# A change to a kernel

A Trainium2 kernel in raw Bass. Each change is traced through the code before it is run; then its result is given, and at the end why.

## The inputs

From the reference program:

~~~python
D_MODEL = 1024
BATCH = 1
SEQ = 256
DEPTH = 2
CHUNK = 64
Q_BLOCK = 128
MLA_HEADS = 8
MLA_NOPE = 64
MLA_ROPE = 32
MLA_V = 64
Q_LORA = 384
KV_LORA = 256
ROPE_THETA = 10000.0
SB_HEADS = 8
SB_DIM = 64
C_HEADS = 16
C_DIM = 64
LEFT_CHUNKS = 8
BAND = (LEFT_CHUNKS + 1) * CHUNK
REL_CLIP = 256
D_FF = -(-8 * D_MODEL // (3 * 256)) * 256
EVEN_IN = Q_LORA + KV_LORA + MLA_ROPE + 3 * SB_HEADS * SB_DIM
MIX_EVEN = MLA_HEADS * MLA_V + SB_HEADS * SB_DIM
MIX_ODD = C_HEADS * C_DIM
N_EVEN = (DEPTH + 1) // 2
N_ODD = DEPTH // 2
RMS_EPS = 1e-6
DEPTH_2 = 1
HEAD_DIM = 64
W_BR = D_MODEL // 2
N_BRANCH = 3
H_A = W_BR // HEAD_DIM
MOBA_BLOCK = 256
MOBA_TOPK = 3
MOBA_QCHUNK = 32
DIL_PAIRS = ((128, 1), (512, 4), (2048, 16))
N_DIL = len(DIL_PAIRS)
H_B = W_BR // HEAD_DIM
DIL_QCHUNK = 64
H_C = W_BR // HEAD_DIM
KV_C = 2
SWA_WINDOW = 128
N_BUCKETS = 32
REL_MAX_DIST = 2048
H_TOT = H_A + N_DIL * H_B + H_C
OFF_A = 0
OFF_B = H_A
OFF_C = H_A + N_DIL * H_B
EPS = 1e-6
def setup_inputs(seed=0):
    out = dict(first_inputs(seed))
    for name, value in second_inputs(seed + 1).items():
        if name != "x":
            out[name + "_2"] = value
    return out
def setup_inputs(seed=0):
    import zlib
    import numpy as np
    out = dict(_drawn_inputs(seed))
    spreads = {}
    factors = {'ev_g_cq': 8.0,
     'ev_g_ckv': 6.355,
     'od_rel_bias': 4.66,
     'ln_g_2': 8.0,
     'qk_g_2': 8.0,
     'sinks_2': 189.834,
     'rel_bias_2': 2.863}
    for name, (base, spread) in spreads.items():
        noise = np.random.default_rng([zlib.crc32(name.encode()), seed]).standard_normal(out[name].shape)
        drawn = base * np.exp(spread * noise) if base else spread * noise
        out[name] = __import__('jax').numpy.asarray(drawn.astype(out[name].dtype))
    for name, factor in factors.items():
        out[name] = (out[name] * factor).astype(out[name].dtype)
    return out
~~~

## The kernel

This version passes the check below. Parts that the changes do not touch are left out, as marked.

~~~python
import math
from contextlib import ExitStack
import numpy as np
import concourse.bass as bass
from concourse import mybir
P = 128
TB = 2
S = TB * P
D = 1024
KT = D // P
FF = 2816
FT = 256
# ... lines 13 to 37 left out
        self.bank = 0
# ... lines 39 to 43 left out
def build_program(nc, x, w_in0, w_uq, w_ukv, w_out0, w_qkv, rel_band, w_out1, w_gate, w_up, w_down, g_final,
# ... lines 45 to 51 left out
    with ctx:
        def sb(name, shape, dt=f32):
# ... lines 54 to 59 left out
        oT_hi = sb("oT_hi", [P, KT, S], f32r)
        oT_lo = sb("oT_lo", [P, KT, S], f32r)
# ... lines 62 to 68 left out
        prT = sb("prT", [P, 2, 2, 384])
# ... lines 70 to 73 left out
        m_chunk = sb("m_chunk", [P, S])
# ... lines 75 to 90 left out
        flat_bias = bias[:, :, :, :].rearrange("p a b c -> p (a b c)")
        flat_heads = heads[:, :, :, :].rearrange("p a b c -> p (a b c)")
# ... lines 93 to 102 left out
        keeps = [flat_bias[:, 768 * i:768 * i + 768].rearrange("p (j c) -> p j c", j=2) for i in range(2)]
        sticks = [flat_bias[:, 768 * i:768 * i + 768].rearrange("p (j c) -> p j c", j=2) for i in (2, 3)]
        kT_mla = flat_bias[:, 4352:6400].rearrange("p (t c) -> p t c", t=4)
        k_rot = flat_bias[:, 6400:6464].rearrange("p (b c) -> p b c", b=TB)
        cq = flat_bias[:, 6528:7296].rearrange("p (b c) -> p b c", b=TB)
        ckv = flat_bias[:, 7296:7808].rearrange("p (b c) -> p b c", b=TB)
        q_mla = flat_heads[:, 0:1536].rearrange("p (b n c) -> p b n c", b=TB, c=MLA_QK)
        k_mla = flat_heads[:, 1536:3072].rearrange("p (b n c) -> p b n c", b=TB, c=MLA_QK)
        v_mla = flat_heads[:, 3072:4096].rearrange("p (b c) -> p b c", b=TB)
        window_kvs = flat_bias[:, 5632:6144].rearrange("p (b c) -> p b c", b=TB)
        swish = flat_bias[:, 2048:5120].rearrange("p (i b c) -> p i b c", i=3, b=TB)
        branch_out = flat_logit[:, 0:1024].rearrange("p (b c) -> p b c", b=TB)
        rot_t = flat_heads[:, 4096:4608].rearrange("p (b n c) -> p b n c", b=TB, c=32)
        m_strict = flat_heads[:, 4608:4864]
        head_outs = [heads[:, 0:TB, 32 + 4 * i:36 + 4 * i, :].rearrange("p t n d -> p t (n d)") for i in range(2)]
        window_outs = [flat_bias[:, c0:c0 + 2 * S].rearrange("p (t c) -> p t c", t=2) for c0 in (5120, 6400)]
        ones = flat_heads[:, 4864:5120]
        onehot = flat_heads[0:32, 1792:1792 + REL]
        rel_f = flat_heads[0:40, 0:REL]
        dist_m = flat_heads[0:40, 384:384 + REL]
        thin = flat_heads[0:40, 1024:1024 + P]
        acc = [ctx.enter_context(nc.psum_tensor(f"acc{i}", [P, 512], f32)) for i in range(4)]
        pair_ps = ctx.enter_context(nc.psum_tensor("pair_ps", [P, 2, 512], f32))
        turn_ps = ctx.enter_context(nc.psum_tensor("turn_ps", [P, 2, 512], f32))
        qkT_ps, out_ps = acc[2], acc[3][:, :]
        turn_banks = [turn_ps[:, 0, :], turn_ps[:, 1, :]]
        pair_banks = [pair_ps[:, 0, :], pair_ps[:, 1, :]]
        acc_banks = [acc[0][:, :], acc[1][:, :]]
        stream_banks = {norm: pair_banks + ([acc[0][:, :], acc[2][:, :]] if norm in (FFN0, FFN1) else turn_banks)
                        for norm in (MIX0, FFN0, MIX1, FFN1, LN2)}
        quarters = [(0, 0), (1, 0), (0, 1), (1, 1)]
        input_banks = [(acc[2][:, :], 0, 1), (pair_banks[0], 1, 1), (pair_banks[1], 2, 2), (turn_banks[0], 4, 2),
                       (turn_banks[1], 6, 2)]
        qk_banks = pair_banks + turn_banks
        side_banks = [acc[2][:, :], acc[3][:, :]]
        mla_banks = [pair_banks[0], pair_banks[1], side_banks[0], pair_banks[0], pair_banks[1],
                     turn_banks[0], turn_banks[1], turn_banks[0]]
# ... lines 140 to 145 left out
        v_tiles = [[qkv[:, 2, blk, :].rearrange("p (t c) -> p t c", t=4) for blk in range(TB)],
                   [bias[:, 2, 0:4, P:S], bias[:, 3, 3:7, P:S]]]
        def logit_tile(kind, t):
            return turn_ps if kind != "mla" and t % 2 else pair_ps
        def prob_tile(kind, t):
            return pair_ps if (kind in groups and t % 2) or (kind, t) == ("band", 5) else turn_ps
        def out_bank(kind, t):
# ... lines 153 to 162 stand in the diff
        ident_full = sem("ident_full")
        gains_full = sem("gains_full")
        row_full = [sem(f"row_full{i}") for i in range(3)]
# ... lines 166 to 175 left out
        unit_used = sem("unit_used")
        blk0_done = sem("blk0_done")
        acc_read = sem("acc_read")
        turned = sem("turned")
# ... lines 180 to 199 left out
        prT_act = sem("prT_act")
        prT_dve = sem("prT_dve")
# ... lines 202 to 204 left out
        out_read = sem("out_read")
# ... lines 206 to 239 left out
        def since(e, s, v):
            if isinstance(v, int) and v <= 0:
                return
            e.wait_ge(s, v)
        def key_cols(blk):
            return (slice(0, 128), slice(128, 256)) if blk == 0 else (slice(128, 384), slice(0, 256))
        def back(cols):
            return slice(S - cols.stop, S - cols.start)
# ... lines 248 to 343 left out
        def _(pool):
# ... lines 345 to 358 left out
            pool.dma_start(class_rows[:, P - 1:S - 1], thin[16:32, :]).then_inc(rel_stored, 16)
# ... lines 360 to 374 left out
            for g in range(2, 4):
                pool.wait_ge(unit_used, FFN_UNITS[1] + 2 + 7 * g)
                pool.dma_start(bias[:, g, :, 0:P], bass.AP(class_rows.tensor, 8 * (g - 2) * (S - 1),
                                                           [[1, P], [S - 1, 8], [1, P]])).then_inc(bias_full[g], 16)
# ... lines 379 to 390 left out
        def _(pe):
# ... lines 392 to 466 left out
            def turn(tile, nkt, banks):
                for k in range(nkt):
# ... lines 469 to 471 left out
                    if k % 2 or k == nkt - 1:
                        done.then_inc(turned, 1)
                        n.bank = n.bank + 1
            def turn_part(norm, blk, part):
                for kt in range(4 * part, 4 * part + 4):
                    c0 = (kt % 2) * S + blk * P
                    done = transpose(stream_banks[norm][kt // 2][:, c0:c0 + P], h[:, blk, P * kt:P * kt + P], ident[:, :])
                    if blk == 1 and kt % 2:
                        done.then_inc(turned, 1)
# ... lines 481 to 483 left out
            def turn_input():
# ... lines 485 to 487 left out
                for blk in range(TB):
                    pe.wait_ge(x_loaded[blk], 16)
                    for bank, kt0, m in input_banks:
# ... lines 491 to 493 left out
                        if blk == 1:
                            done.then_inc(turned, 1)
# ... lines 496 to 544 left out
            def logits(kind, t, pair0, turn0):
                if kind in groups:
                    if t < 2:
                        pe.wait_ge(qkT_read, turn0 + (2, 4)[t])
                    if t == 2:
                        pe.wait_ge(prT_act, pair0 + 2)
                        pe.wait_ge(prT_dve, pair0 + 2)
                else:
                    pe.wait_ge(qkT_read, turn0 + (t + 1))
                    if kind in copied_ahead:
                        if t % 2 == 0:
                            since(pe, logit_read, pair0 + t - 1)
                        if t in copied_ahead[kind]:
                            pe.wait_ge(prT_act, pair0 + copied_ahead[kind][t])
                            pe.wait_ge(prT_dve, pair0 + copied_ahead[kind][t])
                    else:
                        since(pe, logit_read, pair0 + t)
                for j in range(2):
                    if kind == "mla":
                        q, k = [tile[0:MLA_QK, t, S * j:S * j + S] for tile in (qkT, kT_mla)]
                    else:
                        q, k = [qkT[HD * j:HD * j + HD, t % 4, S * i:S * i + S] for i in range(2)]
# ... lines 567 to 572 left out
            def turn_probs(kind, t, pair0):
                if kind == "mla" or kind == "band":
# ... lines 575 to 579 left out
                elif kind in read_ahead and t in read_ahead[kind]:
                    pe.wait_ge(logit_read, pair0 + read_ahead[kind][t])
                else:
                    since(pe, prT_act, pair0 + t)
                    since(pe, prT_dve, pair0 + t)
                for j in range(2):
                    for i in range(prob_width(kind) // P):
                        done = transpose(prob_tile(kind, t)[:, j, P * i:P * i + P],
# ... lines 588 to 594 left out
            def values(kind, t, pair0, v_tile=v_tiles[0]):
                pe.wait_ge(prT_act, pair0 + (t + 1))
                pe.wait_ge(prT_dve, pair0 + (t + 1))
                bank = out_bank(kind, t)
                if kind in groups:
# ... lines 600 to 617 stand in the diff
                pe.wait_ge(out_copied, pair0 + 2 * (half + 1) - 16)
                pe.wait_ge(out_read, pair0 + 2 * half)
                for t in range(2):
                    for blk in range(TB):
                        done = transpose(acc[2][:, S * t + P * blk:S * t + P * blk + P], outs[half][:, t, P * blk:P * blk + P],
# ... lines 623 to 634 left out
            def project(widths, middle, end, classes=False):
# ... lines 636 to 638 left out
                x_hi, x_lo = (oT_hi, oT_lo) if classes else (uT_hi, uT_lo)
# ... lines 640 to 648 left out
            def first_turns(qk, pairs=None):
                if pairs is not None:
                    pe.wait_ge(prT_act, pairs)
                    pe.wait_ge(prT_dve, pairs)
# ... lines 653 to 655 left out
            def sort_scales():
                pe.wait_ge(row_scale, 6)
                for i in range(TB):
                    for blk in range(TB):
                        done = mm(acc[2][HD * blk:HD * blk + HD, TB * i:TB * i + TB], ident[:, i:P:TB], norms[:, LN2, 5, :],
                                  start=True, stop=True, skip_group_check=True)
                done.then_inc(scale_sorted, 1)
            def project_and_attend(kind, copied, following, v_tile, v_before, kind_before, qk=None, classes=False):
# ... lines 664 to 674 left out
                def end(s):
# ... lines 676 to 683 left out
                    if s == 2:
                        two_logits(kind, 2, pair0, turn0)
                        pe.wait_ge(acc_read, copied)
# ... lines 687 to 699 left out
            def project_last_and_attend(kind, copied, v_tile, v_before):
# ... lines 701 to 707 left out
                def end(s):
# ... lines 709 to 714 left out
                    if s == 2:
                        two_logits(kind, 2, pair0, turn0)
                        pe.wait_ge(acc_read, copied)
# ... lines 718 to 725 left out
            def gates_and_attend(kind, qk, copied, closing, kind_before, v_before):
                pair0, turn0 = n.pair, n.turn
                def middle(s):
# ... lines 729 to 734 left out
                    if s == 3:
                        two_logits(kind, 2, pair0, turn0)
                        pe.wait_ge(acc_read, copied)
# ... lines 738 to 743 left out
                def end(s):
                    if s == 0:
                        pe.wait_ge(prT_act, pair0)
                        pe.wait_ge(prT_dve, pair0)
# ... lines 748 to 760 left out
            def halves(x_hi, x_lo, kts, width, first, last, between):
                def run(blk):
                    for step in between[blk]:
                        step()
                chunk_unit(x_hi, x_lo, kts, width, first, last, run)
            def chunk_of(width, *between):
                for i, k0 in enumerate((0, 4)):
                    halves(uT_hi, uT_lo, range(k0, k0 + 4), width, k0 == 0, k0 == 4, between[2 * i:2 * i + 2])
            def output_piece(kt0, i, blk, halves=(0, 1), first=False, last=False):
# ... lines 770 to 773 left out
                for k, kt in enumerate((kt0, kt0 + 1)):
                    xh, xl = oT_hi[:, kt, tokens(blk)], oT_lo[:, kt, tokens(blk)]
                    for j, (xp, wp) in enumerate(((xh, wh), (xh, wl), (xl, wh))):
                        for half in halves:
                            done = mm(acc[2 * blk + half][:, :], xp, wp[:, k, 512 * half:512 * half + 512],
                                      start=first and k == 0 and j == 0, stop=last and k == 1 and j == 2)
                return done
            def band_mixer():
                pair0, turn0, copied = n.pair, n.turn, 2 * n.chunk
# ... lines 783 to 788 stand in the diff
                def logs(t):
                    return lambda: logits("band", t, pair0, turn0)
                def probs(t):
                    return lambda: turn_probs("band", t, pair0)
                def vals(t):
                    def run():
                        pe.wait_ge(acc_read, copied + (6 if t < 4 else 12))
                        values("band", t, pair0)
                    return run
                none = ()
# ... lines 799 to 822 stand in the diff
                output_piece(4, 2, 1).then_inc(unit_used, 1)
                n.pair = pair0 + 8
                pe.wait_ge(out_read, n.pair)
                closing_unit(6, 3, FFN1)
            def first_mixer():
# ... lines 828 to 831 left out
                def stick_turns(t0, copied):
                    def run():
                        pe.wait_ge(acc_read, copied)
# ... lines 835 to 844 left out
                    return lambda: turn_probs("sb", t, 0)
                def sb_values(t):
                    def run():
# ... lines 848 to 853 stand in the diff
                    turn(lambda k, blk: cq[:, blk, P * k:P * k + P], 3, side_banks)
                def turn_ckv():
                    pe.wait_ge(acc_read, 8)
                    pe.wait_ge(qkT_read, 3)
                    turn(lambda k, blk: ckv[:, blk, P * k:P * k + P], 2, side_banks)
                def turn_queries(t):
                    def run():
                        if t < 2:
                            pe.wait_ge(qk_ready, 1)
                            pe.wait_ge(logit_read, 4)
                        turn_mla(q_mla, t, t)
                    return run
                def turn_keys(t):
                    pe.wait_ge(acc_read, 16 if t < 2 else 18)
# ... lines 868 to 874 left out
                def out_piece(i, blk, halves=(0, 1), first=False, last=False):
                    return output_piece(order[i], i, blk, halves, first, last)
                none = ()
                unit_in_parts(0, [(k, 1, first_lo, k + 1) for k in range(3)] + [(3, 1, lo_done, 1)])
                unit_in_parts(4, [(0, 2, first_lo, 4), (2, 2, lo_done, 2)], distances)
                n.chunk = n.chunk + 1
                chunk_of(384, none, (stick_turns(0, 2),), (sb_logits(0), sb_logits(1)), none)
                chunk_of(512, none, none, (turn_cq,), (sb_probs(0),))
# ... lines 883 to 905 stand in the diff
                turn_keys(3)
                logits("mla", 2, 4, 8)
                out_piece(1, 0, (1,))
# ... lines 909 to 918 left out
                pe.wait_ge(out_read, 6)
# ... lines 920 to 926 left out
                pe.wait_ge(out_read, 8)
                closing_unit(2, 3, FFN0)
            def swiglu(norm):
# ... lines 930 to 941 left out
                def turn_hidden(c):
                    pe.wait_ge(u_ready, n0 + c + 1)
                    since(pe, turned_lo, b0 + c)
                    turn(lambda k, blk: hid[:, blk, P * k:P * k + P], 2, turn_banks)
# ... lines 946 to 953 left out
                def last_step(c):
# ... lines 955 to 960 left out
                    for k in range(2):
                        if k == 1:
                            turn_hidden(c)
                        xh, xl = oT_hi[:, k, tokens(1)], oT_lo[:, k, tokens(1)]
# ... lines 965 to 1003 left out
            for i in range(3):
                if i:
                    turn_branch(i, turn_banks)
                for half in range(2):
# ... lines 1008 to 1010 left out
                    if step == 1:
                        pe.wait_ge(out_read, n.pair)
# ... lines 1013 to 1018 left out
            pe.wait_ge(acc_read, n.chunk * 2 - 2)
            pe.wait_ge(turned_lo, n.bank)
            proj_half((4, 5), 0, True, False)
            pe.wait_ge(acc_read, n.chunk * 2)
# ... lines 1023 to 1030 left out
        def _(act):
# ... lines 1032 to 1045 left out
            def round_unit(ahead=2, width=UNIT):
# ... lines 1047 to 1049 left out
                activation(w_hi[:, slot, 0:width], w_raw[:, slot, 0:width], ACT.Copy).then_inc(hi_done, 1)
            def raw_target(n, ahead):
                return n.raw_base + ((n.raw_local + ahead) // RING + 1) * 32
            def slot_step(width=UNIT, ahead_exists=True):
                if ahead_exists:
                    round_unit(2, width)
                next_slot()
# ... lines 1057 to 1063 left out
            def split_banks(dst, kt0, nkt, banks, norm=None):
                for k0 in range(0, nkt, 2):
                    m = min(2, nkt - k0)
                    act.wait_ge(turned, n.bank + 1)
                    if norm is None:
                        done = activation(dst[:, kt0 + k0:kt0 + k0 + m, :].rearrange("p k t -> p (k t)"),
                                          banks[k0 // 2][:, 0:m * S], ACT.Copy)
                    else:
                        for k in range(k0, k0 + m):
                            c = GAIN_COL[norm] + k + (kt0 if norm not in (CQ, CKV) else 0)
                            done = activation(dst[:, kt0 + k, :], banks[k0 // 2][:, (k - k0) * S:(k - k0 + 1) * S],
                                              ACT.Copy, scale=gain_T[:, c:c + 1])
# ... lines 1076 to 1107 left out
            def copy_block(blk, copies):
# ... lines 1109 to 1114 left out
                done.then_inc(acc_read, 1)
# ... lines 1116 to 1121 left out
            def plain(dst, width=512, banks=acc[0:2]):
                return lambda blk: [(dst(blk), banks[blk][:, 0:width], ACT.Copy, scale_of(blk))]
            def copy_pair(t):
                bank = qk_banks[t]
                act.wait_ge(qkT_done, n.turn + 1)
                activation(qkT[:, t, 0:S], bank[:, 0:S], ACT.Copy, scale=g_now[:, 0:1])
                activation(qkT[:, t, S:2 * S], bank[:, S:2 * S], ACT.Copy,
                           scale=g_now[:, 1:2]).then_inc(qkT_read, 1)
                n.turn = n.turn + 1
            def keep_odds(t):
# ... lines 1132 to 1134 left out
                since(act, prob_done, t - 1)
# ... lines 1136 to 1144 left out
                        done = activation(pr[:, j, cols], pr[:, j, cols], ACT.Exp,
                                          bias=negmax8[:, blk, head], accum_out=total8[:, blk, head])
                done.then_inc(prob_done, 1)
# ... lines 1148 to 1160 stand in the diff
                later = None
                for done in chunks:
                    for _ in range(2):
# ... lines 1164 to 1168 left out
                        if 2 <= s:
                            activation(parted(oT_hi, s - 2), in_turn(uT_hi, s - 2).bitcast(f32), ACT.Copy).then_inc(parted_hi, 1)
                        s += 1
                    later = done()
            def copy_outputs(kind, half, pair0, outs):
                act.wait_ge(out_done, pair0 + 2 * (half + 1))
                dst, src = outs[half], acc[3][:, :].rearrange("p (t c) -> p t c", t=2)
                if kind == "classes":
                    dst, src = outs[half].rearrange("p t (i c) -> p t c i", c=TB), acc[3][:, :].rearrange("p (t c i) -> p t c i", t=2, c=TB)
                activation(dst, src, ACT.Copy).then_inc(out_copied, 2)
            def group_gains(gains):
                link(activation(g_now[:, :], g_col[:, gains:gains + 2], ACT.Copy))
# ... lines 1181 to 1282 left out
            def heads_copy(half):
                def run(blk):
                    dst = qkv[:, 0:2, blk, 256 * half:256 * half + 256]
                    copy_part(blk, [(dst, acc[blk][:, :].rearrange("p (i c) -> p i c", i=2), ACT.Copy,
                                     scale_of(blk))])
                return run
            def v_copy(blk):
                copy_part(blk, [(qkv[:, 2, blk, :], acc[blk][:, :], ACT.Copy, scale_of(blk))])
            def turned_copy(dst, bank):
                act.wait_ge(qkT_done, n.turn + 1)
                activation(dst, bank[0:dst.shape[0], :], ACT.Copy).then_inc(qkT_read, 1)
                n.turn = n.turn + 1
            def band_mixer():
                pair0 = n.pair
                def turned(t):
                    turned_copy(qkT[:, t % 4, :], qkT_ps[:, :])
                def exps(t):
                    exponentiate("band", t, pair0, 0)
                def probs(t):
                    copy_probs(t, pair0, "band")
                def outs(t):
                    round_two("band", t, pair0, 0)
# ... lines 1305 to 1310 left out
                turned(0)
                slot_step()
                turned(1)
# ... lines 1314 to 1319 left out
                turned(2)
                slot_step()
                turned(3)
                probs(0)
                v_copy(0)
                exps(2)
                v_copy(1)
                slot_step()
                exps(3)
# ... lines 1329 to 1335 stand in the diff
                probs(3)
                slot_step()
                turned(4)
                slot_step()
                turned(5)
# ... lines 1341 to 1346 stand in the diff
                exps(5)
                turned(6)
                slot_step()
                turned(7)
                probs(4)
                v_copy(0)
                exps(6)
                v_copy(1)
# ... lines 1355 to 1366 stand in the diff
                def cq_copy(blk):
                    copy_part(blk, [(cq[:, blk, :], acc[blk][:, 0:384], ACT.Copy, scale_of(blk))])
                def ckv_copy(blk):
                    copy_part(blk, [(ckv[:, blk, :], acc[blk][:, 0:256], ACT.Copy, scale_of(blk)),
                                    (k_rot[:, blk, :], acc[blk][:, 256:288], ACT.Copy, scale_of(blk))])
                def uq_copy(i):
                    def run(blk):
                        copy_part(blk, [(q_mla[:, blk, 4 * i:4 * i + 4, :].rearrange("p n c -> p (n c)"),
                                         acc[blk][:, 0:384], ACT.Copy, scale_of(blk))])
                    return run
                def ukv_copy(i):
                    def run(blk):
                        src = acc[blk][:, :].rearrange("p (n c) -> p n c", c=128)
                        copy_part(blk, [(k_mla[:, blk, 4 * i:4 * i + 4, 0:HD], src[:, :, 0:HD], ACT.Copy, scale_of(blk)),
                                        (v_mla[:, blk, 256 * i:256 * i + 256].rearrange("p (n c) -> p n c", c=HD),
                                         src[:, :, HD:128], ACT.Copy, scale_of(blk))])
# ... lines 1383 to 1407 left out
                split_banks(oT_hi, 0, 3, side_banks, CQ)
# ... lines 1409 to 1429 left out
                scaled_by(CQ)
                slot_step(1024)
                copy = uq_copy(0)
# ... lines 1433 to 1439 stand in the diff
                copy(1)
                n.norm = CKV
                slot_step()
                copy_probs(3, 0, "sb")
                copy = ukv_copy(0)
# ... lines 1445 to 1457 stand in the diff
                mla_copy(5)
                exponentiate("mla", 0, 4, 0)
                mla_copy(6)
# ... lines 1461 to 1476 left out
            def copy_qkv(i, banks=acc[0:2], v_tile=v_tiles[0]):
                def done(between=None):
                    if i < 2:
                        since(act, qkT_done, n.turn)
                    else:
                        since(act, out_done, n.used)
                    copy_chunk(plain(lambda blk: qkv[:, i, blk, :], banks=banks) if i < 2 else
                               lambda blk: [(v_tile[blk], banks[blk][:, :].rearrange("p (t c) -> p t c", t=4), ACT.Copy,
                                             scale_of(blk))], between)
                return done
            def head_norm(i):
                since(act, summed, n.sums)
                act.wait_ge(acc_read, n.chunk * 2)
# ... lines 1490 to 1502 left out
            def window_kv():
                copy_chunk(lambda blk: [(window_kvs[:, blk, :], acc[blk][:, 0:256], ACT.Copy, scale_of(blk))])
                since(act, qkT_done, n.turn)
                act.wait_ge(swish_done, 1)
                since(act, summed, n.sums)
                act.wait_ge(acc_read, n.chunk * 2)
# ... lines 1509 to 1515 left out
            def swiglu():
                n0, b0 = n.written, n.bank
                def gate(c):
                    act.wait_ge(unit_used, n.unit)
                    since(act, u_ready, n0 + c)
# ... lines 1521 to 1525 left out
                def split_hidden(c, kt=0):
                    act.wait_ge(turned, b0 + c + 1)
                    activation(oT_hi[:, kt:kt + 2, :].rearrange("p k t -> p (k t)"), turn_ps[:, 0, :], ACT.Copy)\
# ... lines 1529 to 1552 left out
            def part_of(unit, k0, m, full, hi):
                c = slice(512 * k0, 512 * (k0 + m))
                act.wait_ge(full, 32)
                activation(w_hi[:, unit, c], w_raw[:, unit, c], ACT.Copy).then_inc(hi, 1)
# ... lines 1557 to 1615 left out
            def sigmoid():
                act.wait_ge(acc_read, n.chunk * 2)
# ... lines 1618 to 1629 left out
            def factors(i, lo, hi):
                def run():
                    act.wait_ge(comb_d, i + 1)
                    activation(comb[:, lo:hi, :, :], comb[:, lo:hi, :, :], ACT.Exp).then_inc(comb_a, 1)
                return run
            def gate_exponentials(step):
                since(act, swish_done, 3) if step == 0 else act.wait_ge(gated, step)
# ... lines 1637 to 1662 left out
        def _(dve):
# ... lines 1664 to 1671 left out
            def split_unit(ahead=2, width=UNIT):
                slot = (n.slot + ahead) % RING
                dve.wait_ge(hi_done, n.unit + (ahead + 1))
                v.tensor_tensor(w_lo[:, slot, 0:width], w_raw[:, slot, 0:width],
                                w_hi[:, slot, 0:width].bitcast(f32), ALU.subtract).then_inc(lo_done, 1)
            def slot_step(width=UNIT, ahead_exists=True):
                if ahead_exists:
                    split_unit(2, width)
                n.next_unit()
# ... lines 1681 to 1740 left out
            def maxima(kind, t, pair0, head0, bias_of):
                pr = probs_of(kind, t)
                dve.wait_ge(logit_done, pair0 + (t + 1))
                since(dve, prT_done, pair0 + max(t - 2, 0) if kind != "mla" else pair0)
                if kind == "classes":
                    class_maxima(t, pr[:, :, 0:S].rearrange("p j (b c) -> p j b c", b=TB), pair0, bias_of)
# ... lines 1747 to 1769 left out
            def stick_odds(t):
                pr = logit[:, t % 3, :, :]
                dve.wait_ge(logit_done, t + 1)
                since(dve, prT_done, t - 2)
                for blk in range(TB):
                    cols, mask_cols = key_cols(blk)
                    done = v.scalar_tensor_tensor(pr[:, :, cols], logit_tile("sb", t)[:, :, cols], STICK_TOP,
                                                  m_strict[:, mask_cols].unsqueeze(1).broadcast_to(
                                                      [P, 2, mask_cols.stop - mask_cols.start]), ALU.min, ALU.add)
# ... lines 1779 to 1788 left out
            def stick_weights(t):
                pr = logit[:, t % 3, :, :]
                v.tensor_tensor(pr, pr, sticks[t % 2], ALU.mult).then_inc(prob_done, 1)
# ... lines 1792 to 1798 stand in the diff
                for blk in range(TB):
                    for j in range(2):
                        pr = probs_of(kind, t)[:, j, key_cols(blk)[0]]
                        done = v.tensor_scalar_mul(pr, pr, rtotal[:, t % 2, blk, j:j + 1])
                done.then_inc(normed, 1)
            def outputs(kind, t, pair0, kt0):
                dve.wait_ge(out_hi, pair0 + (t + 1))
                v.tensor_tensor(oT_lo[:, kt0 + t, :], out_bank(kind, t)[:, 0:S],
                                oT_hi[:, kt0 + t, :].bitcast(f32), ALU.subtract).then_inc(out_read, 1)
# ... lines 1808 to 1814 stand in the diff
                v.tensor_scalar_mul(heads[:, :, h0:h0 + 4, :].rearrange("p b (t n) d -> p b t (n d)", t=2),
                                    acc[2][:, :].rearrange("p (t b c) -> p b t c", t=2, b=TB), 1.0).then_inc(out_read, 2)
            def keep_sums(head0):
# ... lines 1818 to 1824 left out
            def band_mixer():
# ... lines 1826 to 1828 left out
                def tops(t):
                    maxima("band", t, pair0, None, table)
                def norm(t):
                    normalise("band", t, pair0)
                def probs(t):
                    copy_probs(t, pair0, "band")
                def outs(t):
                    two_outputs("band", t, pair0, 0)
# ... lines 1837 to 1844 left out
                probs(0)
                slot_step()
                tops(2)
                tops(3)
                norm(2)
                slot_step()
# ... lines 1851 to 1865 stand in the diff
                slot_step()
                tops(6)
                tops(7)
# ... lines 1869 to 1881 stand in the diff
                    if s >= early:
                        slot_step()
                    if s in after_unit:
# ... lines 1885 to 1887 left out
                    if 2 <= s:
                        v.tensor_copy(parted(oT_lo, s - 2), in_turn(uT_lo, s - 2).bitcast(f32)).then_inc(parted_lo, 1)
# ... lines 1890 to 1994 left out
            def first_mixer():
# ... lines 1996 to 2003 left out
                def query_turns():
                    dve.wait_ge(acc_read, 14)
# ... lines 2006 to 2026 left out
                split_banks(oT_hi, oT_lo, 0, 3, side_banks, CQ)
# ... lines 2028 to 2038 left out
                split_banks(uT_hi, uT_lo, 0, 2, side_banks, CKV)
                slot_step(1152)
                latent_scales()
# ... lines 2042 to 2055 stand in the diff
                maxima("mla", 0, 4, 0, mask)
                maxima("mla", 1, 4, 0, mask)
                normalise("mla", 0, 4)
                maxima("mla", 2, 4, 0, mask)
# ... lines 2060 to 2075 left out
            def swiglu(norm):
                n0, b0, e0 = n.handed, n.bank, n.exps
                def gate(c):
# ... lines 2079 to 2086 left out
                    since(dve, turned, b0 + c)
                    v.tensor_tensor(hid, up_ps, hid_g, ALU.mult).then_inc(u_ready, 1)
                def split_hidden(c, kt=0):
                    dve.wait_ge(turned_hi, b0 + c + 1)
                    lo, hi = [t[:, kt:kt + 2, :].rearrange("p k t -> p (k t)") for t in (oT_lo, oT_hi)]
                    v.tensor_tensor(lo, turn_ps[:, 0, :], hi.bitcast(f32), ALU.subtract).then_inc(turned_lo, 1)
# ... lines 2093 to 2115 left out
            def part_of(unit, k0, m, hi, count, lo):
                c = slice(512 * k0, 512 * (k0 + m))
                dve.wait_ge(hi, count)
                v.tensor_tensor(w_lo[:, unit, c], w_raw[:, unit, c], w_hi[:, unit, c].bitcast(f32), ALU.subtract)\
                    .then_inc(lo, 1)
# ... lines 2121 to 2254 left out
            for i in range(3):
                if i:
                    split_banks(oT_hi, oT_lo, 4 * (i % 2), 4, turn_banks)
                for half in range(2):
# ... lines 2259 to 2271 left out
                    dve.wait_ge(acc_read, 68 + 4 * step)
# ... lines 2273 to 2333 left out
~~~

## The check

Each version is built for the chip and then run in the instruction-level simulator with its race detector on. The run must end, and the outputs must be finite and agree with the reference within bounds. A version can fail by a data race, a semaphore race, a deadlock, NaN or inf, wrong values, a read of memory that it has not written, or a refusal by the build. The simulator fills memory that was never written with NaN and refuses most reads of bytes that still belong to an earlier tile.

## Change 1, to the kernel above

~~~diff
--- before.py
+++ after.py
@@ -153,10 +153,14 @@
             if kind in groups:
                 return acc[3][:, S * (t % 2):S * (t % 2) + S]
             if kind in ("sb", "band"):
-                return two_outs(t - t % 2)[:, S * (t % 2):S * (t % 2) + S]
+                return two_outs(kind, t - t % 2)[:, S * (t % 2):S * (t % 2) + S]
             return pair_banks[t % 2] if kind == "mla" else out_ps
-        def two_outs(t):
-            return acc[3][:, :] if t < 4 else pair_banks[t // 2 - 2]
+        def two_outs(kind, t):
+            return {"sb": turn_banks, "band": [acc[2][:, :], acc[3][:, :]] + pair_banks}[kind][t // 2]
+        more_probs = {"sb": [flat_bias[:, 3072:3840], flat_bias[:, 1536:2304]], "band": [flat_heads[:, 0:768], flat_heads[:, 768:1536]]}
+        more_probs = {kind: [x.rearrange("p (j c) -> p j c", j=2) for x in xs] for kind, xs in more_probs.items()}
+        def turned_probs(kind, t):
+            return more_probs[kind][t % 2] if kind in more_probs and t % 4 > 1 else prT[:, t % 2, :, :]
         copied_ahead = {"band": {3: 1, 5: 4, 7: 5}, "sb": {3: 2}}
         read_ahead = {"band": {0: 2, 1: 4, 4: 6, 5: 7, 6: 8}, "sb": {0: 2, 2: 4}}
         x_loaded = [sem(f"x_loaded{i}") for i in range(TB)]
@@ -600,18 +604,16 @@
                     since(pe, out_copied, pair0 + (t - t % 2) - 16)
                 elif kind == "mla":
                     since(pe, out_read, pair0 + t - 1)
-                elif t < 4:
-                    since(pe, out_read, pair0 + t - t % 2)
                 for blk in range(TB):
                     for j in range(2):
                         c0 = P * (t % 4) + HD * j
                         v = v_mla[:, blk, c0:c0 + HD] if kind == "mla" else value_columns(t, blk, c0, v_tile)
                         if kind == "classes":
                             done = mm(bank[HD * j:HD * j + HD, P * blk:P * blk + P], v,
-                                      prT[:, t % 2, j, P * blk:P * blk + P], start=True, stop=True, skip_group_check=True)
+                                      turned_probs(kind, t)[:, j, P * blk:P * blk + P], start=True, stop=True, skip_group_check=True)
                             continue
                         done = mm(bank[HD * j:HD * j + HD, P * blk:S], v,
-                                  prT[:, t % 2, j, S * blk:S * blk + S - P * blk],
+                                  turned_probs(kind, t)[:, j, S * blk:S * blk + S - P * blk],
                                   start=blk == 0, stop=blk == 1, skip_group_check=True)
                 done.then_inc(out_done, 1)
             def turn_outputs(half, pair0, outs):
@@ -783,6 +785,8 @@
                 def turned(t, after):
                     def run():
                         pe.wait_ge(acc_read, copied + after)
+                        if t == 6:
+                            pe.wait_ge(out_read, pair0 + 2)
                         since(pe, qkT_read, turn0 + t)
                         turn_tokens(t, qkT_ps[:, :])
                     return run
@@ -799,24 +803,24 @@
                 chunk_of(512, none, none, none, none)
                 chunk_of(512, none, (turned(0, 2),), (turned(1, 2),), (logs(0), logs(1)))
                 chunk_of(512, none, (turned(2, 4),), (turned(3, 4), probs(0)), (logs(2), logs(3)))
-                chunk_of(512, none, (probs(1),), (vals(0), vals(1)), (probs(2),))
-                chunk_of(512, (probs(3),), (turned(4, 8),), (turned(5, 8),), (logs(4), logs(5), vals(2), vals(3)))
+                chunk_of(512, none, (probs(1),), none, (probs(2),))
+                chunk_of(512, (probs(3),), (turned(4, 8),), (turned(5, 8),),
+                         (logs(4), logs(5), vals(0), vals(1), vals(2), vals(3)))
                 chunk_of(512, none, (turned(6, 10),), (turned(7, 10), probs(4)), (logs(6), logs(7)))
                 probs(5)()
                 pe.wait_ge(out_read, pair0 + 4)
                 pe.wait_ge(qkT_read, turn0 + 8)
                 pe.wait_ge(lo_done, n.unit + 1)
                 output_piece(0, 0, 1, first=True)
-                pe.wait_ge(prT_act, pair0 + 6)
-                pe.wait_ge(prT_dve, pair0 + 6)
-                vals(4)()
-                vals(5)()
                 probs(6)()
+                pe.wait_ge(acc_read, copied + 12)
                 output_piece(0, 0, 0, first=True).then_inc(unit_used, 1)
                 probs(7)()
                 output_piece(2, 1, 0)
-                vals(6)()
-                vals(7)()
+                pe.wait_ge(prT_act, pair0 + 6)
+                pe.wait_ge(prT_dve, pair0 + 6)
+                for t in range(4, 8):
+                    vals(t)()
                 output_piece(2, 1, 1).then_inc(unit_used, 1)
                 pe.wait_ge(out_read, pair0 + 6)
                 output_piece(4, 2, 0)
@@ -848,6 +852,9 @@
                         pe.wait_ge(acc_read, 10)
                         values("sb", t, 0)
                     return run
+                def all_turned():
+                    pe.wait_ge(prT_act, 4)
+                    pe.wait_ge(prT_dve, 4)
                 def turn_cq():
                     pe.wait_ge(acc_read, 4)
                     pe.wait_ge(qkT_read, 2)
@@ -883,23 +890,24 @@
                 chunk_of(288, (sb_probs(1),), (stick_turns(2, 6),), none, (sb_logits(2), sb_logits(3)))
                 chunk_of(512, none, none, (turn_ckv,), none)
                 pe.wait_ge(turned_lo, n.bank - 1)
-                halves(oT_hi, oT_lo, range(3), 384, True, True, (none, (sb_values(0), sb_values(1))))
+                halves(oT_hi, oT_lo, range(3), 384, True, True, (none, none))
                 halves(oT_hi, oT_lo, range(3), 384, True, True, ((sb_probs(2),), none))
                 pe.wait_ge(turned_lo, n.bank)
                 halves(uT_hi, uT_lo, range(2), 512, True, True, ((sb_probs(3),), none))
                 halves(uT_hi, uT_lo, range(2), 512, True, True,
-                       ((sb_values(2), sb_values(3)), (turn_queries(0), turn_queries(1))))
+                       ((all_turned, sb_values(0), sb_values(1), sb_values(2), sb_values(3)), (turn_queries(0), turn_queries(1))))
                 turn_queries(2)()
                 turn_queries(3)()
                 turn_keys(0)
                 pe.wait_ge(lo_done, n.unit + 1)
-                pe.wait_ge(out_read, 4)
+                pe.wait_ge(out_read, 2)
                 pe.wait_ge(qkT_read, 4 + 3)
                 out_piece(0, 1, first=True)
                 turn_keys(1)
                 logits("mla", 0, 4, 8)
                 pe.wait_ge(acc_read, 18)
                 out_piece(0, 0, first=True).then_inc(unit_used, 1)
+                pe.wait_ge(out_read, 4)
                 turn_keys(2)
                 logits("mla", 1, 4, 8)
                 out_piece(1, 0, (0,))
@@ -1148,13 +1156,13 @@
             def copy_probs(t, pair0, kind):
                 act.wait_ge(prT_done, pair0 + (t + 1))
                 width = prob_width(kind)
-                activation(prT[:, t % 2, 0, 0:width], prob_tile(kind, t)[:, 0, 0:width], ACT.Copy).then_inc(prT_act, 1)
+                activation(turned_probs(kind, t)[:, 0, 0:width], prob_tile(kind, t)[:, 0, 0:width], ACT.Copy).then_inc(prT_act, 1)
             def round_outputs(kind, t, pair0, kt0):
                 act.wait_ge(out_done, pair0 + (t + 1))
                 activation(oT_hi[:, kt0 + t, :], out_bank(kind, t)[:, 0:S], ACT.Copy).then_inc(out_hi, 1)
             def round_two(kind, t, pair0, kt0):
                 act.wait_ge(out_done, pair0 + (t + 2))
-                activation(oT_hi[:, kt0 + t:kt0 + t + 2, :].rearrange("p k t -> p (k t)"), two_outs(t), ACT.Copy)\
+                activation(oT_hi[:, kt0 + t:kt0 + t + 2, :].rearrange("p k t -> p (k t)"), two_outs(kind, t), ACT.Copy)\
                     .then_inc(out_hi, 2)
             def project(chunks, early=0):
                 s = 0
@@ -1329,7 +1337,6 @@
                 probs(1)
                 slot_step()
                 copy = heads_copy(0)
-                outs(0)
                 copy(0)
                 probs(2)
                 copy(1)
@@ -1341,6 +1348,7 @@
                 copy = heads_copy(1)
                 copy(0)
                 exps(4)
+                outs(0)
                 outs(2)
                 copy(1)
                 slot_step()
@@ -1355,12 +1363,12 @@
                 probs(5)
                 exps(7)
                 slot_step()
+                probs(6)
+                slot_step()
+                probs(7)
                 outs(4)
-                probs(6)
-                slot_step()
-                probs(7)
-                slot_step()
                 outs(6)
+                slot_step()
                 n.pair = pair0 + 8
                 slot_step()
             def first_mixer():
@@ -1433,7 +1441,6 @@
                 copy(0)
                 copy(1)
                 slot_step(1024)
-                round_two("sb", 0, 0, 4)
                 copy_probs(2, 0, "sb")
                 copy = uq_copy(1)
                 copy(0)
@@ -1445,13 +1452,14 @@
                 copy(0)
                 copy(1)
                 slot_step()
-                round_two("sb", 2, 0, 4)
+                round_two("sb", 0, 0, 4)
                 copy = ukv_copy(1)
                 copy(0)
                 mla_copy(0)
                 mla_copy(1)
                 mla_copy(2)
                 copy(1)
+                round_two("sb", 2, 0, 4)
                 mla_copy(3)
                 mla_copy(4)
                 slot_step()
@@ -1792,7 +1800,7 @@
             def copy_probs(t, pair0, kind):
                 dve.wait_ge(prT_done, pair0 + (t + 1))
                 width = prob_width(kind)
-                v.tensor_copy(prT[:, t % 2, 1, 0:width], prob_tile(kind, t)[:, 1, 0:width]).then_inc(prT_dve, 1)
+                v.tensor_copy(turned_probs(kind, t)[:, 1, 0:width], prob_tile(kind, t)[:, 1, 0:width]).then_inc(prT_dve, 1)
             def normalise(kind, t, pair0):
                 dve.wait_ge(prob_done, pair0 + (t + 1))
                 link(v.reciprocal(rtotal[:, t % 2, :, :], total8[:, :, 2 * (t % 4):2 * (t % 4) + 2]))
@@ -1808,7 +1816,7 @@
             def two_outputs(kind, t, pair0, kt0):
                 dve.wait_ge(out_hi, pair0 + (t + 2))
                 lo, hi = [x[:, kt0 + t:kt0 + t + 2, :].rearrange("p k t -> p (k t)") for x in (oT_lo, oT_hi)]
-                v.tensor_tensor(lo, two_outs(t), hi.bitcast(f32), ALU.subtract).then_inc(out_read, 2)
+                v.tensor_tensor(lo, two_outs(kind, t), hi.bitcast(f32), ALU.subtract).then_inc(out_read, 2)
             def token_outputs(half, pair0, head0):
                 dve.wait_ge(out_turned, pair0 + 2 * (half + 1) - 16)
                 h0 = head0 + 4 * half
@@ -1851,15 +1859,15 @@
                 probs(1)
                 norm(3)
                 slot_step()
-                outs(0)
                 probs(2)
                 slot_step()
                 probs(3)
                 slot_step()
                 tops(4)
                 tops(5)
+                outs(0)
+                outs(2)
                 norm(4)
-                outs(2)
                 slot_step()
                 norm(5)
                 probs(4)
@@ -1869,13 +1877,13 @@
                 probs(5)
                 norm(6)
                 norm(7)
+                probs(6)
+                slot_step()
+                probs(7)
+                slot_step()
                 outs(4)
-                probs(6)
-                slot_step()
-                probs(7)
-                slot_step()
-                slot_step()
                 outs(6)
+                slot_step()
                 n.pair = pair0 + 8
             def project(done, after_unit={}, early=0):
                 for s in range(6):
@@ -2042,14 +2050,14 @@
                 dve.wait_ge(rel_stored, 16 * 3)
                 key_turns()
                 slot_step(1024)
-                two_outputs("sb", 0, 0, 4)
                 copy_probs(2, 0, "sb")
                 slot_step(1024)
                 query_turns()
                 copy_probs(3, 0, "sb")
                 slot_step()
+                two_outputs("sb", 0, 0, 4)
+                slot_step()
                 two_outputs("sb", 2, 0, 4)
-                slot_step()
                 slot_step()
                 mask = lambda t, cols: m_chunk[:, back(cols)].unsqueeze(1).broadcast_to(
                     [P, 2, cols.stop - cols.start])
~~~

### Trace

1. The hunks in order.
   - `two_outs(kind, t)`: sb goes to `turn_banks[0/1]`; band goes to acc[2], acc[3], pair 0, pair 1. `turned_probs` sends pairs with `t % 4 > 1` to spare tiles: sb flat_bias 3072:3840 and 1536:2304, band flat_heads 0:768 and 768:1536.
   - `values`: drops the sb/band `out_read` wait and reads `turned_probs`.
   - PE band `turned(6)`: gains `out_read, pair0 + 2`.
   - PE band schedule: values 0..3 end chunk five, values 4..7 follow `probs(7)`, and `acc_read, copied + 12` becomes explicit.
   - PE first mixer: `all_turned`, sb values 0..3 in the fourth half unit, and `out_read` split into 2 and 4.
   - ACT: `copy_probs`, `round_two` and the order of both mixers.
   - DVE: the same for `copy_probs`, `two_outputs` and order.

2. Spare sb tiles. t=2 uses 3072:3840 and t=3 uses 1536:2304. `sticks` are 1536:2304 and 2304:3072, so the t=3 tile is `sticks[0]`, which `stick_weights(2)` reads on DVE. Can the t=3 copy overwrite it early? `copy_probs(3)` waits `prT_done` 4. That transpose reads the finished t=3 weights, which DVE makes after `stick_weights(2)`, whose own increment is `prob_done`. The tile is dead by then. 3072:3840 lies between `sticks` (end 3072) and `kT_mla` (start 4352), and no printed first-mixer view covers it; `swish` (2048:5120) is a later user. Lines 93 to 102 are left out, so a hidden view there cannot be excluded.

3. Spare band tiles. flat_heads 0:1536 is `q_mla`, and earlier `rel_f`, `dist_m` and `thin`. These belong to the first mixer, before FFN0. `dve.wait_ge(rel_stored, 16 * 3)` covers the stores from `thin`. No printed band line touches heads 0:1536.
   Both halves are written before use: ACT writes j=0, DVE writes j=1, and `values` waits `prT_act` and `prT_dve` at t+1. Widths of 384 fit the 2x384 tile. Plain SBUF views serve as matmul operands, as `v_mla` and `v_tiles` views of the same tensors do.

4. Tile reuse. sb t=0,1 stay in prT[0], prT[1], and t=2,3 use the spares, so delaying values 0 and 1 past `probs(3)` loses nothing. MLA next writes prT[0] after `prT_done` 5. That increment comes from a later PE instruction, and the Trainium skill states that matmuls complete in program order.
   Band: t=4 rewrites prT[0] after `probs(4)` in chunk six, behind value 0 in chunk five. t=6 and t=7 rewrite the spares after `probs(6)` and `probs(7)`, behind values 2 and 3. Values 4..7 then read four distinct tiles.

5. sb PSUM. `turn_ps` is both the odd logit tile and the sb probability tile. Values 0,1 write turn 0 and 2,3 write turn 1. `all_turned` waits 4 on both copy semaphores, so every probability read has ended. The removed `out_read` wait guarded one shared acc[3]; two banks now make it unnecessary.
   Next users: `mla_banks` gives queries pair 0, pair 1, acc[2], pair 0 and, on the evident index 4+t, keys pair 1, turn 0, turn 1, turn 0. `turn_keys(1)` follows `out_read` 2, and `turn_keys(2)` follows `out_read` 4. Each bank is evacuated first.

6. Is `out_read` 2 enough for `out_piece(0, 1)`? It reads the two slots from `order[0]`; `order` is left out. sb outputs fill slots 4..7, and 2 covers slots 4 and 5, so the wait fits order[0]=4. `out_piece(1, ...)` comes after `out_read` 4. acc[2] was query 2's bank and is covered by `qkT_read, 4 + 3`; acc[3] was a side bank in `turn_ckv`, covered by `turned_lo`.

7. First-mixer progress. PE sends probs 3 in the third half unit, then blocks in `all_turned`. ACT's `copy_probs(3)` precedes `ukv_copy(0)`, and DVE's follows `query_turns`, which waits `acc_read` 14 from the earlier uq copy. Both can run. ACT then does ukv 0, a slot step and `round_two` 0, needing `out_done` 2, which PE now issues.
   `round_two` 2 follows `copy(1)`; values 3 preceded that on PE. DVE's widths 1024, 1024, then three default steps match ACT's, so the step before `two_outputs` 0 needs only rounding done before `copy_probs(3)`, and the next needs the one before `round_two` 0. PE at `out_read` 2 waits on no later PE work. At `out_read` 4, ACT's `round_two` 2 stands before `mla_copy(3)`, so it is not behind key 2. No cycle.

8. Band acc[2]. `qkT_ps` is acc[2], now also the bank of values 0,1. Can values 0 overwrite turn 5 before ACT copies it? `logs(5)` stands before `vals(0)` and waits `qkT_read, turn0 + 6`. Can turn 6 overwrite values 0,1? The new `out_read, pair0 + 2` closes that. `output_piece(0, 0, 1)` writes acc[2] and acc[3] after `out_read` +4 and `qkT_read` +8.

9. Band pair banks. Logit 6 and probability 5 share `pair_ps`. `read_ahead` 5:7 makes `probs(5)` wait until logit 6 is read, and the retained waits for `pair0 + 6` put values 4 after the copy of probability 5. `probs(7)` waits count 7 before reusing `turn_ps`. acc[0]/acc[1] in `output_piece(0, 0, 0)` have the restored `acc_read` +12. ACT and DVE on different pair banks do not collide.

10. Band progress, middle. ACT runs `copy(0)`, `exps(4)`, `outs(0)`, `outs(2)`, `copy(1)`. PE issues `logs(4)`, `logs(5)` and values 0..3 together, and needs only prT counts up to 4, which ACT and DVE reached earlier. DVE runs tops 4 and 5 before `outs(0)`, so `exps(4)` is fed. `turned(6)` comes later on PE and gets `out_read` from DVE before `norm(4)`.

11. Band progress, end. ACT moves a slot step behind `outs(6)`; could DVE's step before `outs(4)` need it? Call ACT's last four steps A, B, C, D and DVE's last three a, b, c. ACT's A follows `exps(7)`, which needs `tops(7)`, and DVE's step before `tops(6)` therefore cannot need A. Hence a needs at most A, b at most B, c at most C. C follows `outs(6)` on ACT, and c follows `outs(6)` on DVE.
    PE reaches values 7 after prT 8: ACT and DVE both do `probs(7)` before any `outs(4)`. `probs(6)` on PE precedes the `unit_used` of output unit 0, so a step B that waits for that slot is served. No cycle is visible.

12. Accumulation. `start=blk == 0` for t=1 clears the bits of a bank whose t=0 group has already finished; data stay, as the Trainium skill states for `first_mm`. The two pairs use separate column halves.

13. Weighing. Every moved read has a closing wait. The riskiest new access is acc[2] shared by `qkT_ps` and values 0,1, closed by `logs(5)` before and by `pe.wait_ge(out_read, pair0 + 2)` after. The remaining doubt is a hidden user of flat_bias 3072:3840 or flat_heads 0:1536. The forecast is a pass.

Verdict before the run: it passes the check (chance of passing: 77 in 100).

### Result

The version passed the check. It also gave the right result on a Trainium2 chip.

## Why change 1 passed

A near version failed with a data race:

~~~text
PsumBankConflict: PSUM bank conflict (core 0): PE WRITE(acc1) and the earlier Activation READ(acc1) both use PSUM bank 1, partitions 0-31, and nothing orders them: the earlier instruction is Activation instruction #312 and engine PE is only synchronized with Activation instructions through #311.
Prior Instruction I-5229 : ACT Activation wait:S[unit_used]>=63 out=[dt.float32@qkv_set+2560:[[3072, 128], [1, 512]]] in=[dt.float32@acc1_set:[[512, 128], [1, 512]], 0, dt.float32@norms_set+75:[[128, 128], [1, 1]], 0] func=ActivationFunctionType.Copy  update:S[acc_read]++1
[cut]
~~~

From that version to this one:

~~~diff
--- before.py
+++ after.py
@@ -814,4 +814,5 @@
                 output_piece(0, 0, 1, first=True)
                 probs(6)()
+                pe.wait_ge(acc_read, copied + 12)
                 output_piece(0, 0, 0, first=True).then_inc(unit_used, 1)
                 probs(7)()
~~~

The change moves the values of pairs 4 and 5 behind `probs(7)`. In the starting kernel `vals(4)()` stood ahead of `output_piece(0, 0, 0, first=True)` and carried `pe.wait_ge(acc_read, copied + (6 if t < 4 else 12))`. That wait also protected the output piece, which writes `acc[2 * blk + half]` with blk 0: acc[0] and acc[1]. Once the values moved, the wait went with them. The new `pe.wait_ge(acc_read, copied + 12)` puts it back.

The near version lacks only this line. Its message names a PE write to acc1 against an Activation read of acc1 into `qkv_set+2560`. That offset is 2·1024 + 512, so the read is `v_copy(1)`, whose `acc_read` increment is the awaited one. PE was synchronized through instruction #311 and the read is #312; likely #311 is the end of `exps(6)`, which stands just before `v_copy(1)` and feeds the turn of pair 6. Nothing else printed between `probs(6)()` and the piece waits for that copy.

The rule comes from the message: PE and Activation accesses to one PSUM bank and quadrant must be ordered. The Trainium skill agrees that such an overlap is a hardware error. On the chip the near version is not run.

The trace in hindsight. The forecast was right. Step 9 decided it: "acc[0]/acc[1] in `output_piece(0, 0, 0)` have the restored `acc_read` +12". It closes the real risk, though step 13 ranked acc[2] as riskier.

Step 6 is false at "acc[3] was a side bank in `turn_ckv`": that call turns 2 tiles, which make one bank, acc[2] by the `k0 // 2` index in `split_banks`. acc[3] was last a side bank in `stick_turns(2, 6)`, and the `qkT_read, 4 + 3` wait covers it too.

Step 6 rested on a guess for `order[0]`, step 5 on the index 4+t, and steps 2, 3 and 11 on partly omitted code. The pass reports no conflict over flat_bias 3072:3840 or flat_heads 0:1536, and no deadlock in either tail.

To carry over. When a block that carries a semaphore wait is moved later on its engine, check each instruction it used to precede for a PSUM bank that relied on that wait, here acc[0] and acc[1] behind `acc_read`.
